# A change to a kernel

A Trainium2 kernel in raw Bass. Each change is traced through the code before it is run; then its result is given, and at the end why.

## The inputs

From the reference program:

~~~python
D_MODEL = 1024
BATCH = 1
SEQ = 256
DEPTH = 1
MEM_LEN = 256
MOBA_HEADS = 8
MOBA_HEAD_DIM = 64
MOBA_BLOCK = 256
MOBA_TOPK = 3
MOBA_Q_CHUNK = 32
RET_HEADS = 4
RET_QK_DIM = 128
RET_V_DIM = 128
RET_CHUNK = 128
ROPE_BASE = 10000.0
MEM_HEADS = 4
MEM_HEAD_DIM = 128
REL_BUCKETS = 32
REL_MAX_DIST = 2048
D_FF = 2816
CONV_WIDTH = 3
EPS = 1e-6
NEG_INF = -1e30
MOBA_W = MOBA_HEADS * MOBA_HEAD_DIM
RET_QK_W = RET_HEADS * RET_QK_DIM
RET_V_W = RET_HEADS * RET_V_DIM
MEM_W = MEM_HEADS * MEM_HEAD_DIM
IN_SIZES = (MOBA_W, MOBA_W, MOBA_W, RET_QK_W, RET_QK_W, RET_V_W, RET_V_W, MEM_W, D_MODEL, D_MODEL, D_MODEL)
IN_SPLIT_AT = tuple(int(s) for s in np.cumsum(IN_SIZES)[:-1])
D_IN = int(sum(IN_SIZES))
DEPTH_2 = 2
CHUNK = 64
RMS_EPS = 1e-6
M_HEADS = 4
M_HEAD_DIM = D_MODEL // 4
M_WIDTH = M_HEADS * M_HEAD_DIM
CONV_K = 4
P_GROUPS = 4
P_WINDOWS = (2, 4, 8, 16)
P_GROUP_DIM = D_MODEL // 4
P_WIDTH = P_GROUPS * P_GROUP_DIM
A_OUT_IN = M_WIDTH + P_WIDTH
C_HEADS = 8
def setup_inputs(seed=0):
    out = dict(first_inputs(seed))
    for name, value in second_inputs(seed + 1).items():
        if name != "x":
            out[name + "_2"] = value
    return out
def setup_inputs(seed=0):
    import zlib
    import numpy as np
    out = dict(_drawn_inputs(seed))
    spreads = {}
    factors = {'g_mix': 2.688,
     'ret_gn_gain': 5.795,
     'g_mem': 8.0,
     'g_ffn': 2.864,
     'conv_b': 2.73,
     'a_conv_b_2': 4.038,
     'a_head_norm_g_2': 7.662,
     'a_skip_2': 8.0,
     'c_norm_g_2': 8.0,
     'c_q_norm_g_2': 8.0,
     'c_kv_norm_g_2': 8.0,
     'c_qn_g_2': 8.0,
     'c_kn_g_2': 8.0}
    for name, (base, spread) in spreads.items():
        noise = np.random.default_rng([zlib.crc32(name.encode()), seed]).standard_normal(out[name].shape)
        drawn = base * np.exp(spread * noise) if base else spread * noise
        out[name] = jnp.asarray(drawn.astype(out[name].dtype))
    for name, factor in factors.items():
        out[name] = (out[name] * factor).astype(out[name].dtype)
    return out
~~~

## The kernel

This version passes the check below. Parts that the changes do not touch are left out, as marked.

~~~python
from contextlib import ExitStack
import numpy as np
import concourse.bass as bass
from concourse import mybir
F32 = mybir.dt.float32
F32R = mybir.dt.float32r
I32 = mybir.dt.int32
ALU = mybir.AluOpType
ACT = mybir.ActivationFunctionType
AX = mybir.AxisListType.X
P = 128
D = 1024
S = 256
# ... lines 14 to 23 left out
PHASES = [
    ("memkv", 4, 2, "act"), ("qkv", 16, 8, "mix"), ("z", 12, 6, "act"), ("br", 6, 6, "dve"),
    ("wout", 4, 2, "res"), ("up", 22, 22, "dve"), ("down", 11, 2, "res"),
    ("xp", 4, 2, "act"), ("zp", 4, 4, "dve"), ("pool", 1, 4, "dve"), ("xm", 4, 4, "dve"),
    ("om", 4, 2, "act"), ("wv", 1, 2, "act"), ("wq", 1, 4, "act"), ("wk", 1, 4, "act"),
    ("zm", 4, 4, "dve"), ("aout", 8, 2, "res"),
# ... lines 30 to 34 left out
def plan():
    at, first, chunks = 0, {}, []
    count = {"act": 0, "dve": 0, "res": 0}
    parts = 0
    for name, np_, nc_, owner in PHASES:
        first[name] = (at, len(chunks))
        for c in range(nc_):
            o = owner if owner != "mix" else ("dve" if c == GR else "act")
            count[o] += 2 if o == "res" else 1
# ... lines 44 to 53 left out
            chunks.append((o, count[o], end, parts if inside else None))
# ... lines 55 to 57 left out
def p0(name):
    return FIRST[name][0]
# ... lines 60 to 78 left out
ML0 = p0("zm")
# ... lines 80 to 93 left out
def head_at(n):
    for kind, start, count in (("moba", MOBA0, MOBA_H), ("ret", RET0, RET_H), ("mem", MEM0, MEM_H)):
        if start <= n < start + count:
# ... lines 97 to 100 left out
LATE_SPLIT = (p0("up"), p0("xp") - 1, p0("xp"), p0("xp") + 1, p0("cu") - 1, p0("cu"), p0("cu") + 1)
# ... lines 102 to 106 left out
def program(nc, ins, out):
    ctx = ExitStack()
    with ctx:
# ... lines 110 to 127 left out
        [[x1hi, x1lo], [zm, pe_t, qpe], [pe_q], [_x1, memt], [sq]] = overlay(
            16384, [("x1hi", [P, KB, S], F32R), ("x1lo", [P, KB, S], F32R)],
            [("zm", [P, KB, S], F32), ("pe_t", [P, 2, 4 * P], F32), ("qpe", [P, T, MLA_H, 64], F32)],
# ... lines 131 to 133 left out
        [[tok], [hthi, htlo, gbuf, ubuf, gfin],
         [ybhi, yblo, om, xmhi, xmlo, v_ml, xc], [_1, _2, _3, q_ml, k_ml], [_4, _5, _6, xp, zp],
         [cz, qn_c, qp_c, kn_c, v_c, kpe, cu, cqhi, cqlo], [_7, _8, _9, _10, _11, _12, ohi, olo]] = overlay(
            57344,
            [("tok", [P, 14, T, 512], F32)],
            [("hthi", [P, FB, S], F32R), ("htlo", [P, FB, S], F32R),
             ("gbuf", [P, 2, 2, S], F32), ("ubuf", [P, 2, 2, S], F32), ("gfin", [P, D], F32)],
# ... lines 141 to 145 left out
            [("f4", [P, PIECE], F32), ("f5", [P, PIECE], F32), ("f6", [P, PIECE], F32),
             ("xp", [P, T, D], F32), ("zp", [P, KB, S], F32)],
# ... lines 148 to 202 left out
        s_mm = sem("piece_multiplied")
# ... lines 204 to 207 left out
        s_kt, s_hg, s_diag, s_rm, s_rrow, s_tap, s_tapx, s_zd = (sem(n) for n in (
# ... lines 209 to 211 left out
        s_dve = sem("dve_own_order")
# ... lines 213 to 228 left out
        s_tanh, s_cv, s_gelu, s_h, s_hhi, s_hlo = (sem(n) for n in (
# ... lines 230 to 257 left out
        def pcol(name, i=0):
            a = PCOL[name][0] + i
            return par[:, a:a + 1]
        hc = lambda i: half[:, i:i + 1]
        def wait_chunk(eng, c):
            _, _, piece, part = CHUNKS[c]
            if part is None:
                eng.wait_ge(s_mm, piece + 1)
            else:
                eng.wait_ge(s_part, part)
        def chunk_free(eng, c):
            if c >= 0:
                eng.wait_ge(s_emptied[CHUNKS[c][0]], CHUNKS[c][1])
        def bank(c, t=0):
            return G[2 * (c % 2) + t]
        def fills(name):
            base, kb = TURN[name]
            return base, (kb + 1) // 2, kb
        DEST = {"ya": (x1hi, x1lo, 0),
                "yr": (x1hi, x1lo, 4), "ym": (x0hi, x0lo, 4), "merged": (x0hi, x0lo, 0),
                "ffn": (x1hi, x1lo, 0), "ml": (x0hi, x0lo, 0), "mla": (x0hi, x0lo, 0),
                "ckv": (cqhi, cqlo, 0), "cq": (cqhi, cqlo, 2)}
        GAIN = {"ffn": "g_ffn", "ml": "a_norm", "mla": "c_norm",
                "ckv": "ckv_norm", "cq": "cq_norm"}
        def gain(name, kb):
            if name in GAIN:
                return pcol(GAIN[name], kb)
            if name == "yr":
                return hc(kb)
            return 0.5 if name == "merged" else 1.0
        def turn_bank(name, i):
            return A[0] if name in ("ya", "yr", "ym") else A[i]
        def turn_source(name, t, kb):
            c = slice(kb * P, kb * P + P)
            if name in TURNED_FROM:
                return (xn if name == "ml" else xres)[:, t, c]
            if name in CU:
                a = CU[name][0] + kb * P
                return cu[:, t, a:a + P]
            if name in ("ya", "yr", "ym"):
                return tok[:, {"ya": 0, "yr": 3, "ym": 7}[name], t, c]
            return tok[:, 10 + kb // 4, t, (kb % 4) * P:(kb % 4) * P + P]
        def turn_steps(p):
            found = [("cq", range(2))] if p == CQ_STEP else []
            for n, s in (("ya", 26), ("yr", 28), ("ym", 32)):
                if p in (s, s + 1):
                    found.append((n, [p - s]))
            return found
        def wait_residual(eng, name, h, t):
# ... lines 307 to 312 stand in the diff
        block = ctx.enter_context(nc.Block())
        @block.sync
        def _(sp):
            sp.dma_start(par[:, :], ins["params"]).then_inc(s_par, 16)
            for n in range(2):
                sp.dma_start(memt[:, 4 * n:4 * n + 4, :].rearrange("p k s -> p (k s)"),
                             ins["memt"][:, n * 4 * S:n * 4 * S + 4 * S]).then_inc(s_memt[n], 16)
            for p in range(RING):
                sp.dma_start(raw[:, p, :], ins["weights"][p]).then_inc(s_piece[p], 16)
                if p == 0:
                    sp.dma_start(tok[:, 12:14, :, :].rearrange("p a b c -> p (a b c)"), ins["mem"])\
                        .then_inc(s_mem, 16)
                if p == 1:
                    sp.dma_start(xt[:, :, :].rearrange("p k s -> p (k s)"), ins["xt"]).then_inc(s_xt, 16)
            sp.dma_start(ident[:, :], ins["ident"]).then_inc(s_ident, 16)
            rounds = NPIECES // RING
            with sp.Fori(1, rounds) as r:
                for j in range(RING):
                    sp.wait_ge(s_lo, r * RING + (j + 1 - RING))
                    sp.dma_start(raw[:, j, :], ins["weights"][bass.ds(r * RING + j, 1)]
                                 .rearrange("a p n -> p (a n)")).then_inc(s_piece[j], 16)
            for p in range(rounds * RING, NPIECES):
                sp.wait_ge(s_lo, p - RING + 1)
                sp.dma_start(raw[:, p % RING, :], ins["weights"][p]).then_inc(s_piece[p % RING], 16)
            for t in range(T):
                for h in range(2):
                    sp.wait_ge(s_out, 2 * t + h + 1)
                    sp.dma_start(out[t * P:t * P + P, h * 512:h * 512 + 512],
                                 xres[:, t, h * 512:h * 512 + 512]).then_inc(s_store, 16)
            sp.wait_ge(s_store, 64)
        @block.tensor
        def _(pe):
            mm = nc.tensor.matmul
            def passes(o, xh, xl, wh, wl, start, stop):
                mm(o, xh, wh, start=start, stop=False)
                mm(o, xh, wl, start=False, stop=False)
                return mm(o, xl, wh, start=False, stop=stop)
            def passes_t(o, xh, xl, wh, wl, start, stop):
                mm(o, wh, xh, start=start, stop=False)
                mm(o, wh, xl, start=False, stop=False)
                return mm(o, wl, xh, start=False, stop=stop)
            def piece_ready(p):
                pe.wait_ge(s_lo, p + 1)
            def tokens_piece(p, xh, xl, kbs, banks, width, first, last, mid=None):
                r = p % RING
                for t in range(T):
                    ts = slice(t * P, t * P + P)
                    for j, kb in enumerate(kbs):
# ... lines 361 to 459 left out
            def first_two_up(p):
                ffn = fills("ffn")[0]
                turn("ffn", (2, 3), (0,))
                for n in range(2):
                    chunk_free(pe, c0("up") + n - 2)
# ... lines 465 to 479 left out
            def half_block(p, n, b, kb):
                r = (p + n) % RING
                ws = slice(b * P + kb * 2 * P, b * P + kb * 2 * P + P)
                return passes_t(bank(c0("up") + n)[:, b * S:b * S + S], x1hi[:, kb, :], x1lo[:, kb, :],
# ... lines 484 to 794 left out
            for p in range(1, Z0):
# ... lines 796 to 822 left out
                if p in (p0("up") + 1, p0("down") + 10, p0("aout") + 7):
                    continue
# ... lines 825 to 836 left out
                elif (name, i_) == ("up", 0):
                    first_two_up(p)
                    continue
                elif (name, i_) in (("down", 9), ("aout", 6)):
                    last_two(p, name, i_)
                    continue
# ... lines 843 to 858 left out
                elif name in ("up", "zp", "xm", "zm"):
                    xh, xl = (x1hi, x1lo) if name == "up" else (x0hi, x0lo)
# ... lines 861 to 928 left out
        def _(act):
            count = [0]
            def order(i):
                count[0] += 1
                i.then_inc(s_act, 1)
                act.wait_ge(s_act, count[0])
# ... lines 935 to 975 left out
            def boundary(p):
# ... lines 977 to 985 left out
                if p == p0("up"):
# ... lines 987 to 1023 left out
            FREE = {"ya": p0("qkv"), "yr": p0("qkv"), "ym": p0("br"), "merged": p0("br"),
                    "ffn": p0("wout"), "ml": p0("up"), "mla": p0("cu") - 2, "ckv": p0("cu"), "cq": p0("cu")}
# ... lines 1026 to 1105 left out
            def xc_act(p):
                i = p - p0("xm") - 2
                if 0 <= i < 4:
                    act.wait_ge(s_tapx, i + 1)
# ... lines 1110 to 1114 left out
                i = p - p0("xm") - 3
                if 0 <= i < 4:
                    act.wait_ge(s_silu, i + 1)
                    if i == 0:
                        act.wait_ge(s_mm, p0("xm"))
# ... lines 1120 to 1149 left out
                if n == 2:
                    chunk_free(act, c0("uq") + 2)
                    i = nc.scalar.activation(cz[:, :, :].rearrange("p t d -> p (t d)"), qn_c[:, :, :, :].rearrange("p t h d -> p (t h d)"), ACT.Square)
                i.then_inc(s_csq, 1)
            def k_scale(h):
                if h >= MLA_H:
                    return
                act.wait_ge(s_crk, 1)
                for t in range(T):
                    i = nc.scalar.activation(kn_c[:, t, h, :], kn_c[:, t, h, :], ACT.Copy,
                                             scale=rqk[:, 1, t, h:h + 1])
                i.then_inc(s_ckn, 1)
            def z_tanh(n):
                act.wait_ge(s_csqr, 3)
                act.wait_ge(s_mm, Z0 + 2 * n + 2)
                for t in range(T):
                    i = nc.scalar.activation(cz[:, t, n * 512:n * 512 + 512], bank(c0("cz") + n, t)[:, :],
                                             ACT.Tanh, scale=hrstd[:, HALF["mla"], t:t + 1])
                i.then_inc(s_cz, 1)
            def mla_o_hi(h):
                act.wait_ge(s_ot, h + 1)
                if h == 0:
                    act.wait_ge(s_mm, Z0)
                nc.scalar.activation(ohi[:, h, :], A[0][:, 0:S], ACT.Copy, scale=0.5).then_inc(s_ohi, 1)
            def mla_tail():
                k_scale(0)
                k_scale(1)
                mla_squares(2)
                split(Z0 + 2)
                for e in range(14):
                    if e % 2 == 0:
                        split(piece_of(e) + 2)
                    if 4 <= e < MLA_H + 4:
                        mla_o_hi(e - 4)
                    if 2 <= e < MLA_H + 2:
                        act.wait_ge(s_lp, e - 1)
                        nc.scalar.copy(prob_t[:, e % 2, 0:TRI], A[2][:, 0:TRI]).then_inc(s_lpe, 1)
                    if e in (2, 6):
                        z_tanh((e - 2) // 4)
                    if 1 <= e < MLA_H + 1:
                        h = e - 1
                        act.wait_ge(s_lse, h + 1)
                        for t, (a, b) in enumerate(((0, P), (P, TRI))):
                            i = nc.scalar.activation(prob[:, h % 2, a:b], prob[:, h % 2, a:b], ACT.Exp,
                                                     bias=nmax[:, h % 4, t:t + 1], scale=1.0,
                                                     accum_out=psumr[:, h % 4, t:t + 1])
                        i.then_inc(s_lx, 1)
                    if e < 2:
                        for k in (2 * e, 2 * e + 1):
# ... lines 1199 to 1209 stand in the diff
                    if owner == "act" or (name, n) == ("qkv", GR):
                        wait_chunk(act, c)
                    if name in ("up", "xm", "zp", "zm"):
                        chunk_free(act, c)
                    if name in ("memkv", "qkv", "z"):
                        slot = {"memkv": (8, 9), "qkv": range(8), "z": (10, 11, 12, 13, 1, 2)}[name][n]
                        if (name, n) == ("qkv", GR):
                            for t in range(T):
                                i = nc.scalar.activation(tok[:, 11, t, :], bank(c, t)[:, :], ACT.Tanh,
                                                         scale=hrstd[:, HALF["mix"], t:t + 1])
                            i.then_inc(s_tanh, 1)
                            continue
                        if n == 0 and name != "z":
                            act.wait_ge(s_rs, RS[{"memkv": "mem", "qkv": "mix"}[name]])
                        if name == "z" and n == 1:
                            chunk_free(act, c0("qkv") + GR)
                        if name == "z" and n == 2:
                            act.wait_ge(s_rot, 1)
                        if name == "z" and n == 4:
                            act.wait_ge(s_jo, MOBA_H)
                        for t in range(T):
                            if name == "z":
                                done = nc.scalar.activation(tok[:, slot, t, :], bank(c, t)[:, :], ACT.Tanh,
                                                            scale=hrstd[:, HALF["mix"], t:t + 1])
                            else:
                                done = nc.scalar.activation(tok[:, slot, t, :], bank(c, t)[:, :], ACT.Copy,
                                                            scale=rs_col("mem" if name == "memkv" else "mix", t))
                    elif name == "up":
                        kind, i = n % 2, n // 2
                        buf = (gbuf, ubuf)[kind][:, i % 2, :, :]
                        if i >= 2:
                            act.wait_ge(s_hlo, i - 1)
                        for b in range(2):
                            blk = kind * FB + 2 * i + b
                            o = nc.scalar.activation(buf[:, b, :], u_up[:, n % 2, b, :], ACT.Identity,
                                                     bias=pcol("conv_b", blk), scale=pcol("conv_w", 88 + blk))
                        o.then_inc(s_cv, 1)
                    elif name == "xm":
                        for b in range(2):
                            blk = 2 * n + b
                            nc.scalar.activation(xc[:, blk, :], prob[:, n % 2, b * S:b * S + S], ACT.Identity,
                                                 bias=pcol("a_conv_b", blk), scale=pcol("a_conv_w", 24 + blk))
                        nc.scalar.copy(xmhi[:, 2 * n:2 * n + 2, :].rearrange("p k s -> p (k s)"),
                                       prob[:, n % 2, :]).then_inc(s_cv, 1)
                    elif name in ("zp", "zm"):
                        dst, z = (prob_t, zp) if name == "zp" else (pe_t, zm)
                        if n >= 2:
                            act.wait_ge(s_zd, (0 if name == "zp" else 4) + n - 1)
# ... lines 1258 to 1268 left out
                            act.wait_ge(s_yblo, 4)
                        for t in range(T):
                            done = nc.scalar.activation(om[:, t, n * 512:n * 512 + 512], bank(c, t)[:, :],
                                                        ACT.Tanh, scale=hrstd[:, HALF["ml"], t:t + 1])
                    elif name == "wv":
                        for t in range(T):
                            done = nc.scalar.copy(v_ml[:, t, n * 512:n * 512 + 512], bank(c, t)[:, :])
                    elif name in ("wq", "wk"):
                        dst = (q_ml if name == "wq" else k_ml)[:, 2 * n:2 * n + 2, :]
                        if name == "wq" and n == 0:
                            act.wait_ge(s_mm, p0("wv") + 1)
                        done = nc.scalar.activation(dst.rearrange("p k s -> p (k s)"), bank(c)[:, :],
                                                    ACT.Copy, scale=1.0 if name == "wq" else 1.0 / 16)
                    elif name == "cu":
                        a = (0, 320)[n]
                        if n == 0:
                            act.wait_ge(s_rs, RS["mla"])
                        for t in range(T):
                            done = nc.scalar.activation(cu[:, t, a:a + CUW[n]], bank(c, t)[:, 0:CUW[n]],
                                                        ACT.Copy, scale=rs_col("mla", t))
                    elif name == "uq":
                        if n == 0:
                            act.wait_ge(s_rs, RS["cq"])
                        dst = (qp_c[:, :, :, :], qn_c[:, :, 0:4, :], qn_c[:, :, 4:8, :])[n]
                        for t in range(T):
                            done = nc.scalar.activation(dst[:, t].rearrange("p h d -> p (h d)"), bank(c, t)[:, :],
                                                        ACT.Copy, scale=rs_col("cq", t))
                    elif name == "ukv":
                        if n == 0:
                            act.wait_ge(s_rs, RS["ckv"])
                        dst = (kn_c, kn_c, v_c, v_c)[n][:, :, 4 * (n % 2):4 * (n % 2) + 4, :]
                        for t in range(T):
                            done = nc.scalar.activation(dst[:, t].rearrange("p h d -> p (h d)"), bank(c, t)[:, :],
                                                        ACT.Copy, scale=rs_col("ckv", t))
                    if owner == "act":
                        done.then_inc(s_emptied["act"], 1)
            act.wait_ge(s_par, 16)
            input_hi("mem", (0, 1))
            act.dma_start(relb[0:32, :], ins["rel_bias"]).then_inc(s_rel, 16)
            act.dma_start(onehot[:, :], ins["onehot"]).then_inc(s_c1, 16)
            split_first()
            act.dma_start(xres[:, :, :].rearrange("p t d -> p (t d)"), ins["x"]).then_inc(s_x, 16)
            act.dma_start(decay[:, :, :].rearrange("p h n -> p (h n)"), ins["decay"]).then_inc(s_c1, 16)
            act.dma_start(rcos[:, :, :].rearrange("p t n -> p (t n)"), ins["rcos"]).then_inc(s_rc, 16)
            act.dma_start(rsin[:, :, :].rearrange("p t n -> p (t n)"), ins["rsin"]).then_inc(s_rc, 16)
            act.dma_start(wgate[:, :, :].rearrange("p k g -> p (k g)"), ins["wgate"]).then_inc(s_gat, 16)
            act.dma_start(posi[:, :], ins["positions"]).then_inc(s_pos, 16)
            input_hi("mem", (2, 3))
            split(1)
# ... lines 1318 to 1323 stand in the diff
                ml_act(p)
                xc_act(p)
                if p == 2:
                    input_hi("mix", range(4))
                if p == 20:
                    act.wait_ge(s_gat, 16)
                    nc.scalar.copy(wghi[:, :, :], wgate[:, :, :]).then_inc(s_gh, 1)
                if p == p0("aout") + 4:
                    mla_angles()
                boundary(p)
                for name, step in SCALED.items():
                    if step == p:
                        squares(name)
                for name, which in turn_steps(p):
                    turn_hi(name, which)
                if p == p0("up"):
                    act.dma_start(gfin[:, :], ins["gfin"]).then_inc(s_gfin, 16)
                    for dst, src in ((poolb[:, :, :, :].rearrange("p g t s -> p (g t s)"), "poolb"),
                                     (mtri[:, :], "mtri"), (mmla[:, :], "mmla"), (invf[:, :], "invf"),
                                     (sel[:, :, :].rearrange("p h n -> p (h n)"), "sel")):
# ... lines 1344 to 1356 stand in the diff
                    act.wait_ge(s_mixm, b + 1)
                    nc.scalar.copy(x1hi[:, 2 * b:2 * b + 2, :].rearrange("p k s -> p (k s)"),
                                   A[2 + b % 2][:, :]).then_inc(s_mixhi, 1)
                if p == p0("pool") + 1:
                    for g in range(4):
                        chunk_free(act, c0("pool") + g)
                        nc.scalar.copy(ybhi[:, 2 * g:2 * g + 2, :].rearrange("p k s -> p (k s)"),
                                       ybt[:, g, :]).then_inc(s_ybhi, 1)
                if p == p0("ukv") + 1:
# ... lines 1366 to 1372 stand in the diff
            V = nc.vector
            count = [0]
            def order(i):
                count[0] += 1
                i.then_inc(s_dve, 1)
                dve.wait_ge(s_dve, count[0])
            def split(p):
                if p >= NPIECES:
                    return
                dve.wait_ge(s_hi, p + 1)
                V.tensor_tensor(wlo[:, p % RING, :], raw[:, p % RING, :],
                                whi[:, p % RING, :].bitcast(F32), ALU.subtract).then_inc(s_lo, 1)
            def rsqrt(dst, src, over, w):
                v, u = rs_a[:, 0, 0:w], rs_a[:, 1, 0:w]
                order(V.tensor_scalar(v, src, over, EPS, ALU.mult, ALU.add))
                order(V.tensor_scalar(dst.bitcast(I32), v.bitcast(I32), 1, None, ALU.logical_shift_right))
                order(V.tensor_scalar(dst.bitcast(I32), dst.bitcast(I32), -1.0, float(0x5f3759df),
                                      ALU.mult, ALU.add))
                order(V.tensor_scalar(v, v, -0.5, None, ALU.mult))
                for n in range(3):
                    order(V.tensor_tensor(u, dst, dst, ALU.mult))
                    order(V.tensor_tensor(u, u, v, ALU.mult))
                    last = V.scalar_tensor_tensor(dst, u, 1.5, dst, ALU.add, ALU.mult)
                    if n < 2:
                        order(last)
                return last
            def normed(name):
                n = SUMS.index(name)
                dve.wait_ge(s_ss, n + 1)
                if name in CU:
                    rsqrt(rstd[:, 2 * n:2 * n + 2], stats[:, 2 * n:2 * n + 2],
                          1.0 / (CU[name][1] - CU[name][0]), 2).then_inc(s_rs, 1)
                    return
                last = rsqrt(rstd[:, 2 * n:2 * n + 2], stats[:, 2 * n:2 * n + 2], 1.0 / D, 2)
                if name == "mem":
                    last.then_inc(s_rs, 1)
                    return
                order(last)
                V.tensor_scalar(hrstd[:, HALF["mix"], :], rstd[:, 2 * n:2 * n + 2], 0.5, None, ALU.mult)\
                    .then_inc(s_rs, 1)
            def two(tile, name):
                n = 2 * SUMS.index(name)
                return tile[:, n:n + 2]
            def summed(name):
                dve.wait_ge(s_ss, SUMS.index(name) + 1)
                order(V.tensor_tensor(two(stats, name), hs[:, HS[name], :, 0], hs[:, HS[name], :, 1], ALU.add))
            def diagonal(name):
                for t in range(T):
# ... lines 1421 to 1455 left out
            def boundary(p):
# ... lines 1457 to 1466 left out
                if p == p0("up"):
# ... lines 1468 to 1476 left out
                    residual("down", 1, 0)
                if p == p0("xp"):
                    residual("down", 1, 1)
                    split(p + 1)
                    norm_final()
                    split(p + 2)
                if p == p0("xp") + 1:
                    turn_lo("ml", (2, 3))
                    split(p + 2)
                    norm_ml()
                if p == p0("xp") + 2:
                    for t in range(T):
                        V.tensor_scalar(xres[:, t, :], xn[:, t, :], rs_col("final", t), None, ALU.mult)
                if p == p0("cu") - 2:
                    residual("aout", 0, 0)
                    residual("aout", 0, 1)
                if p == p0("cu") - 1:
                    turn_lo("mla", (0, 1))
                    residual("aout", 1, 0)
                if p == p0("cu"):
                    residual("aout", 1, 1)
                    split(p + 1)
                    split(p + 2)
                if p == p0("cu") + 1:
                    turn_lo("mla", (2, 3))
                    norm_mla()
                    split(p + 2)
                if p == p0("cu") + 3:
                    turn_lo("ckv", (0,))
            def tap_up(n):
                kind, k = n % 2, n // 2
                dve.wait_ge(s_cv, n + 1)
                taps(u_up[:, n % 2, :, :], (gbuf, ubuf)[kind][:, k % 2, :, :],
                     [lambda b, j=j: pcol("conv_w", j * 44 + kind * FB + 2 * k + b) for j in (1, 0)],
                     (1, 2)).then_inc(s_tap, 1)
            def tap_xm(n):
                dve.wait_ge(s_cv, 22 + n + 1)
                k = slice(2 * n, 2 * n + 2)
                V.tensor_tensor(xmlo[:, k, :].rearrange("p k s -> p (k s)"), prob[:, n % 2, :],
                                xmhi[:, k, :].rearrange("p k s -> p (k s)").bitcast(F32), ALU.subtract)\
                    .then_inc(s_xmlo, 1)
                taps(prob[:, n % 2, :].rearrange("p (b s) -> p b s", b=2), xc[:, k, :],
                     [lambda b, j=j: pcol("a_conv_w", j * 8 + 2 * n + b) for j in (2, 1, 0)],
                     (1, 2, 3)).then_inc(s_tapx, 1)
            def tanh_gate(name, n):
                dve.wait_ge(s_tanh, (1 if name == "zp" else 5) + n + 1)
                dst, th = (zp, prob_t) if name == "zp" else (zm, pe_t)
                z = dst[:, 2 * n:2 * n + 2, :].rearrange("p k s -> p (k s)")
# ... lines 1525 to 1532 stand in the diff
                            tap_xm(n)
                        else:
                            tanh_gate(name, n)
            def input_lo(name, pairs):
                src, hi, lo, col, n = (memt, x1hi, x1lo, "g_mem", 0) if name == "mem" else (
                    xt, x0hi, x0lo, "g_mix", 4)
                for i in pairs:
                    dve.wait_ge(s_inhi, n + i + 1)
                    for kb in (2 * i, 2 * i + 1):
                        last = V.scalar_tensor_tensor(lo[:, kb, :], src[:, kb, :], pcol(col, kb),
                                                      hi[:, kb, :].bitcast(F32), ALU.mult, ALU.subtract)
                    last.then_inc(s_inlo, 1)
            def split_first():
                dve.wait_ge(s_hi0, 1)
                V.tensor_tensor(wlo[:, 0, 0:D], raw[:, 0, 0:D], whi[:, 0, 0:D].bitcast(F32),
                                ALU.subtract).then_inc(s_lo0, 1)
                dve.wait_ge(s_hi, 1)
                V.tensor_tensor(wlo[:, 0, D:PIECE], raw[:, 0, D:PIECE], whi[:, 0, D:PIECE].bitcast(F32),
                                ALU.subtract).then_inc(s_lo, 1)
            def turn_lo(name, which):
                base, _, kbs = fills(name)
                hi, lo, d0 = DEST[name]
                for i in which:
                    dve.wait_ge(s_thi, base + i + 1)
                    b, m = turn_bank(name, i), min(2, kbs - 2 * i)
                    for j in range(m):
                        if isinstance(gain(name, 0), float):
                            if j:
                                continue
                            k = slice(d0 + 2 * i, d0 + 2 * i + 2)
                            args = (lo[:, k, :].rearrange("p k s -> p (k s)"), b[:, :], gain(name, 0),
                                    hi[:, k, :].rearrange("p k s -> p (k s)").bitcast(F32))
                        else:
                            k = d0 + 2 * i + j
                            args = (lo[:, k, :], b[:, j * S:j * S + S], gain(name, 2 * i + j),
                                    hi[:, k, :].bitcast(F32))
                        last = V.scalar_tensor_tensor(*args, ALU.mult, ALU.subtract)
                    last.then_inc(s_tlo, 1)
            def head_dve(p):
                if head_at(p - 3):
                    kind, h = head_at(p - 3)
                    j = job(kind, h)
                    dve.wait_ge(s_jo, j + 1)
                    if kind == "ret":
                        for t in range(T):
                            i = V.bn_stats(bn[:, t, :], A[3][:, t * P:t * P + P])
                        order(i)
                        for t in range(T):
# ... lines 1581 to 1651 left out
            def ml_dve(p):
# ... lines 1653 to 1684 left out
                if 2 <= e < ML_H + 2:
# ... lines 1686 to 1693 left out
                    V.tensor_tensor(xc[:, 2 * h:2 * h + 2, :], xc[:, 2 * h:2 * h + 2, :],
                                    zm[:, 2 * h:2 * h + 2, :], ALU.mult).then_inc(s_mya, 1)
# ... lines 1696 to 1701 left out
            def xc_dve(p):
                i = p - p0("xm") - 2
# ... lines 1704 to 1709 left out
                i = p - p0("xm") - 3
# ... lines 1711 to 1818 left out
                        h = e - 4
                        dve.wait_ge(s_ohi, h + 1)
                        V.scalar_tensor_tensor(olo[:, h, :], A[0][:, 0:S], 0.5, ohi[:, h, :].bitcast(F32),
                                               ALU.mult, ALU.subtract).then_inc(s_olo, 1)
                    if 1 <= e < MLA_H + 1:
                        mla_bias(e - 1)
                    if e < MLA_H:
                        mla_copy(e)
                    if e == 0:
                        mla_q()
                    if e % 2 == 0:
                        split(piece_of(e) + 2)
                for t in range(T):
                    for h in range(2):
                        dve.wait_ge(s_co, 2 * t + h + 1)
                        x = xres[:, t, h * 512:h * 512 + 512]
                        V.tensor_tensor(x, out_bank(t, h)[:, :], x, ALU.add).then_inc(s_out, 1)
            def taps(u, buf, cols, shifts):
                for s_, col in zip(shifts, cols):
                    for b in range(2):
                        i = V.scalar_tensor_tensor(buf[:, b, s_:S], u[:, b, 0:S - s_], col(b),
                                                   buf[:, b, s_:S], ALU.mult, ALU.add)
                    if s_ != shifts[-1]:
                        order(i)
                return i
            def empty(p):
                for c, (owner, number, end, part) in enumerate(CHUNKS):
                    if end != p or owner != "dve":
                        continue
                    name = [n for n, *_ in PHASES if c0(n) <= c][-1]
                    n = c - c0(name)
                    wait_chunk(dve, c)
                    if name == "qkv":
                        dve.wait_ge(s_tanh, 1)
                        for t in range(T):
                            i = V.scalar_tensor_tensor(tok[:, 6, t, :], tok[:, 11, t, :], 1.0, bank(c, t)[:, :],
                                                       ALU.add, ALU.mult)
                    elif name == "br":
                        br, half_ = divmod(n, 2)
                        zs = ((10, 11), (12, 13), (1, 2))[br][half_]
                        chunk_free(dve, c0("z") + 2 * br + half_)
                        for t in range(T):
                            i = V.scalar_tensor_tensor(tok[:, zs, t, :], tok[:, zs, t, :], 1.0, bank(c, t)[:, :],
                                                       ALU.add, ALU.mult)
                        if br >= 1:
                            order(i)
                            m = 10 + half_
                            i = V.tensor_tensor(tok[:, m, :, :], tok[:, m, :, :], tok[:, zs, :, :], ALU.add)
# ... lines 1867 to 1872 stand in the diff
                               "zm": lambda: zm[:, 2 * n:2 * n + 2, :]}[name]()
                        i = V.tensor_tensor(dst, bank(c)[:, :].rearrange("p (b s) -> p b s", b=2),
                                            rrow[:, :].unsqueeze(1).broadcast_to([P, 2, S]), ALU.mult)
                    elif name == "pool":
                        for b in range(2):
                            blk = 2 * n + b
                            i = V.scalar_tensor_tensor(ybt[:, n, b * S:b * S + S], bank(c)[:, b * S:b * S + S],
                                                       hc(4 + blk), zp[:, blk, :], ALU.mult, ALU.mult)
                    i.then_inc(s_emptied["dve"], 1)
            dve.wait_ge(s_par, 16)
            for o, (name, w) in ((0, ("gn", 4)), (4, ("pool_scale", 8)), (12, ("skip", 8))):
                a = PCOL[name][0]
                i = V.tensor_scalar(half[:, o:o + w], par[:, a:a + w], 0.5, None, ALU.mult)
            order(i)
            input_lo("mem", (0, 1))
            split_first()
            input_lo("mem", (2, 3))
            split(1)
# ... lines 1891 to 1899 stand in the diff
                gates_dve(p)
                if p == 2:
                    input_lo("mix", range(4))
                if p == 20:
                    dve.wait_ge(s_gh, 1)
                    V.tensor_tensor(wglo[:, :, :], wgate[:, :, :], wghi[:, :, :].bitcast(F32),
                                    ALU.subtract).then_inc(s_gl, 1)
                if p == p0("aout") - 1:
                    angles()
                boundary(p)
                for name, step in SCALED.items():
                    if step == p:
                        normed(name)
                for name, which in turn_steps(p):
                    turn_lo(name, which)
                if p0("pool") - 3 <= p <= p0("pool"):
                    b = p - (p0("pool") - 3)
                    dve.wait_ge(s_mixhi, b + 1)
                    V.tensor_tensor(x1lo[:, 2 * b:2 * b + 2, :].rearrange("p k s -> p (k s)"),
                                    A[2 + b % 2][:, :],
                                    x1hi[:, 2 * b:2 * b + 2, :].rearrange("p k s -> p (k s)").bitcast(F32),
                                    ALU.subtract).then_inc(s_mixlo, 1)
                if p == p0("ukv"):
                    mla_pe_k()
                if p == p0("uq") + 2:
                    mla_q_pe()
                empty(p)
            mla_tail()
        @block.gpsimd
        def _(pool):
            Q = nc.gpsimd
            count = [0]
            def order(i):
                count[0] += 1
                i.then_inc(s_pool, 1)
                pool.wait_ge(s_pool, count[0])
            Q.memset(relw[32:33, :, :], 1.0).then_inc(s_memset, 1)
            pool.wait_ge(s_memset, 1)
            pool.wait_ge(s_rel, 16)
            for h in range(MOBA_H):
                if h >= 2:
                    pool.wait_ge(s_rb, h - 1)
                Q.tensor_copy(relw[0:32, h % 2, :], relb[0:32, h:h + 1].broadcast_to([32, P])).then_inc(s_rbw, 1)
                if h >= 1:
                    pool.wait_ge(s_rbs, h)
                    pool.dma_start(scratch[h - 1].rearrange("(p n) -> p n", p=P), brows[:, (h - 1) % 2, :])\
                        .then_inc(s_rbd[(h - 1) % 2], 16)
            pool.wait_ge(s_rbs, MOBA_H)
# ... lines 1948 to 1971 left out
            for i in range(11):
                u = ubuf[:, i % 2, :, :]
                pool.wait_ge(s_gelu, i + 1)
                pool.wait_ge(s_tap, 2 * i + 2)
                Q.tensor_tensor(u, gbuf[:, i % 2, :, :], u, ALU.mult).then_inc(s_h, 1)
# ... lines 1977 to 2138 left out
~~~

## The check

Each version is built for the chip and then run in the instruction-level simulator with its race detector on. The run must end, and the outputs must be finite and agree with the reference within bounds. A version can fail by a data race, a semaphore race, a deadlock, NaN or inf, wrong values, a read of memory that it has not written, or a refusal by the build. The simulator fills memory that was never written with NaN and refuses most reads of bytes that still belong to an earlier tile.

## Change 1, to the kernel above

~~~diff
--- before.py
+++ after.py
@@ -307,6 +307,11 @@
             eng.wait_ge(s_res, RES[name] + 2 * h + t + 1)
         def out_bank(t, h):
             return G[2 * ((c0("cz") + t) % 2) + h]
+        def late_chunks(name, p, count):
+            n = p - p0(name) - 2
+            if name == "zp" and n == 2:
+                return (2, 3)
+            return (n,) if 0 <= n < (3 if name == "zp" else count) else ()
         def rs_col(name, t):
             n = 2 * SUMS.index(name) + t
             return rstd[:, n:n + 1]
@@ -1199,11 +1204,13 @@
                             act.wait_ge(s_lpt, k + 1)
                             nc.scalar.copy(pe_q[:, k, :], A[3 - k % 2][:, :]).then_inc(s_ltp, 1)
                     k_scale(e + 2)
-            def empty(p):
+            def empty(p, late):
                 for c, (owner, number, end, part) in enumerate(CHUNKS):
                     if end != p:
                         continue
                     name = [n for n, *_ in PHASES if c0(n) <= c][-1]
+                    if late != (name in ("up", "xm", "zp", "zm")):
+                        continue
                     n = c - c0(name)
                     done = None
                     tanh_to = lambda t: prob_t[:, t, :]
@@ -1318,6 +1325,7 @@
             for p in range(Z0):
                 if p not in LATE_SPLIT:
                     split(p + 2)
+                empty(p - 1, True)
                 for h in rel_heads(p):
                     rel_copy(h)
                 head_act(p)
@@ -1344,13 +1352,13 @@
                         act.dma_start(dst, ins[src]).then_inc(s_c2, 16)
                 gates_act(p)
                 i = p - p0("up")
-                if 2 < i < 24 and i % 2 == 1:
-                    act.wait_ge(s_h, (i - 1) // 2)
-                    k = i - 3
+                if 3 < i < 25 and i % 2 == 0:
+                    act.wait_ge(s_h, (i - 2) // 2)
+                    k = i - 4
                     nc.scalar.copy(hthi[:, k:k + 2, :], ubuf[:, (k // 2) % 2, :, :]).then_inc(s_hhi, 1)
-                if 0 < i < 23 and i % 2 == 1:
-                    act.wait_ge(s_tap, i)
-                    g = gbuf[:, (i // 2) % 2, :, :]
+                if 1 < i < 23 and i % 2 == 0:
+                    act.wait_ge(s_tap, i - 1)
+                    g = gbuf[:, (i // 2 - 1) % 2, :, :]
                     nc.scalar.activation(g, g, ACT.Gelu).then_inc(s_gelu, 1)
                 if p0("pool") - 3 <= p <= p0("pool"):
                     b = p - (p0("pool") - 3)
@@ -1366,7 +1374,7 @@
                     mla_squares(0)
                 if p == p0("uq") + 1:
                     mla_squares(1)
-                empty(p)
+                empty(p, False)
             mla_tail()
         @block.vector
         def _(dve):
@@ -1525,8 +1533,7 @@
                 V.scalar_tensor_tensor(z, th[:, n % 2, :], 1.0, z, ALU.add, ALU.mult).then_inc(s_zd, 1)
             def late(p):
                 for name, count_ in (("up", 22), ("xm", 4), ("zp", 4), ("zm", 4)):
-                    n = p - p0(name) - 1
-                    if 0 <= n < count_:
+                    for n in late_chunks(name, p, count_):
                         if name == "up":
                             tap_up(n)
                         elif name == "xm":
@@ -1867,6 +1874,8 @@
                     elif name in ("up", "xm", "zp", "zm"):
                         if n == 0 and name in ("up", "zp"):
                             dve.wait_ge(s_rrow, 1 if name == "up" else 2)
+                        if n >= 2 and name in ("up", "xm"):
+                            dve.wait_ge(s_tap if name == "up" else s_tapx, n - 1)
                         dst = {"up": lambda: u_up[:, n % 2, :, :],
                                "xm": lambda: prob[:, n % 2, :].rearrange("p (b s) -> p b s", b=2),
                                "zp": lambda: zp[:, 2 * n:2 * n + 2, :],
@@ -1891,9 +1900,9 @@
             for p in range(Z0):
                 if p == p0("uq"):
                     mla_k()
+                late(p)
                 if p not in LATE_SPLIT:
                     split(p + 2)
-                late(p)
                 head_dve(p)
                 ml_dve(p)
                 xc_dve(p)
~~~

### Trace

1. The diff, in order.
- Hunk 1 adds `late_chunks`: index `n = p - p0(name) - 2` (was `- 1`); for "zp" it yields 0, 1, then (2, 3) together.
- Hunk 2 gives ScalarE's `empty` a flag that separates "up", "xm", "zp", "zm" from the other phases.
- Hunk 3 adds `empty(p - 1, True)` after ScalarE's `split(p + 2)`, so those chunks are handled one step later. It touches, among others, `gbuf`, `ubuf`, `u_up`, `xc`, `xmhi`, `prob`, `prob_t`, `pe_t`, `zp`, `zm`, `s_cv`, `s_tanh`, `s_hlo`, `s_zd`.
- Hunk 4 moves the `hthi` copy (`s_h`, `s_hhi`) and the Gelu (`s_tap`, `s_gelu`) from odd to even `i`.
- Hunk 5 limits the end-of-step call to `empty(p, False)`.
- Hunk 6 makes VectorE's `late` use `late_chunks`.
- Hunk 7 adds a wait on `s_tap`/`s_tapx` before VectorE overwrites `u_up` or `prob`.
- Hunk 8 puts `late(p)` before VectorE's `split(p + 2)`.

2. When a chunk ends. Take `i = p - p0("up")`. The computation of `end` is in lines left out. The passing code fixes it from below: ScalarE waits `s_tap >= i` at odd `i` before its own `empty(p)`, and `tap_up(i - 1)` needs `s_cv >= i`. So chunk `n` is activated by step `n`. With 22 pieces for 22 chunks, chunk `n` ends at `i = n`. After the change ScalarE activates chunk `n` at the start of step `n + 1`, and VectorE taps it at the start of step `n + 2`.

3. Gelu count. The new condition is `1 < i < 23 and i % 2 == 0`.
- i = 2: `s_tap >= 1`, slot `(1 - 1) % 2 = 0`, pair 0. `tap_up(0)` runs at VectorE's step 2 and needs `s_cv >= 1`, given at ScalarE's step 1.
- i = 12: `s_tap >= 11`, slot 1, pair 5.
- i = 22: `s_tap >= 21`, slot `10 % 2 = 0`, pair 10.
The values 2, 4, …, 22 are 11 trips, equal to GpSimd's `range(11)`. The bound 23 still admits the last pair, so `s_gelu` reaches 11.

4. `hthi` copy. The new condition is `3 < i < 25`, even.
- i = 4: `s_h >= 1`, `k = 0`, `ubuf` slot 0.
- i = 14: `s_h >= 6`, `k = 10`, slot 1.
- i = 24: `s_h >= 11`, `k = 20`, slot 0.
That is 11 copies. GpSimd's trip j waits `s_gelu >= j + 1` (step 2j + 2) and `s_tap >= 2j + 2` (`tap_up(2j + 1)` at VectorE's step 2j + 3). Both come before step 2j + 4 and depend on nothing in it.

5. The wait on `s_hlo`. In the "up" branch, `act.wait_ge(s_hlo, i - 1)` guards pair index ≥ 2, for the g chunk as well as the u chunk. Does the `hthi` copy it depends on still precede it in ScalarE's stream?
- Before: chunk 4 (g, pair 2) ran at the end of step 4 with `s_hlo >= 1`; the copy of pair 0 ran at step 3.
- After: chunk 4 runs at the start of step 5; the copy of pair 0 runs at step 4. Chunk 20 runs at the start of step 21 with `s_hlo >= 9`; pair 8 is copied at step 20.
ScalarE's own order holds. The producer of `s_hlo` is not printed. VectorE's per-step calls `head_dve`, `ml_dve`, `xc_dve`, `gates_dve` do not name it, and GpSimd's loop continues into lines left out, so its step cannot be fixed from the printed code.

6. Reuse of `u_up`. VectorE's `empty` writes `u_up[:, n % 2]` for chunk `n` at the end of step `n`. Readers of chunk `n - 2` are ScalarE's Identity and `tap_up(n - 2)`, which now sits at the start of the same step. The new line `dve.wait_ge(s_tap ..., n - 1)` passes only after `tap_up(n - 2)` completes. That tap waited `s_cv >= n - 1`, carried by the last ScalarE read. For n = 2 the wait is 1; for n = 21 it is 20, raised by `tap_up(19)` at step 21. For "xm", n = 2 waits `s_tapx >= 1` from `tap_xm(0)` earlier in the step. Each awaited increment is issued earlier on the same queue, so this cannot hang, and the overwrite is ordered.

7. `late` before `split`. VectorE at step p waits for ScalarE's activation of chunk `p - 2`, issued at the start of ScalarE's step p − 1. ScalarE's activation at step p waits `chunk_free(act, c)` for VectorE's `empty(p - 1)`, which needs TensorE's piece p − 1, which needs `s_lo >= p`, from `split` at step p − 3. All these edges lead from step p back to step p − 1 or earlier. The tail: `first_two_up` may end chunks 0 and 1 together; its body is partly left out, and a common end at i = 1 would contradict step 2's bound only for chunk 0.

8. "zp". Set i = p − p0("zp"). ScalarE handles chunk n at step n + 1 and for n ≥ 2 waits `s_zd >= n - 1`. Chunk 2 at step 3 needs `tanh_gate(0)` at VectorE's step 2. Chunk 3 at step 4 needs `tanh_gate(1)` at step 3. At VectorE's step 4, which is `p0("pool")`, both gates 2 and 3 run; gate 3 waits `s_tanh >= 5`, raised at the start of ScalarE's step 4. VectorE's `empty(p0("pool"))` reads `zp` at the end of that step, after both gates. Formerly gate 3 also sat in step 4, ahead of `split`'s successor calls in the same way. `s_tanh` order stays qkv, zp, zm.

9. "xm" against `xc_act`. With i = p − p0("xm"), `xc_act` at step i = 2 waits `s_tapx >= 1`. `tap_xm(0)` runs at the start of VectorE's step 2 and needs `s_cv >= 23`, raised at ScalarE's step 1. At step 5 it waits `s_tapx >= 4`; `tap_xm(3)` needs `s_cv >= 26`, raised at the start of ScalarE's step 4. No cycle appears. `xc_dve` follows `late` within the step.

10. Neighbours of the moved blocks.
- `xmhi` and `xc` share the overlay with `xp`, `zp` and `ybhi`; writing later cannot precede readers that earlier writing already followed.
- `xmlo` chunk 3 is now written at `p0("om") + 1`, before "wv"; TensorE's waits on `s_xmlo` are left out.
- `tanh_gate("zm", 3)` moves to `p0("aout") + 1`. `ml_dve` multiplies `xc` by `zm[:, 2h:2h + 2]` for `2 <= e`; with `ML0 = p0("zm")` and h = e − 2, gate h runs at the start of that same step, before `ml_dve`. The definition of `h` and any wait on `s_zd` there are left out.
- `hthi` block 20 is written at "down" piece 2, long before the last "down" piece would use it; TensorE's wait is left out.

11. Weighing. Counts of `s_gelu`, `s_hhi`, `s_tap`, `s_zd` and `s_tanh` are unchanged, and every printed wait is fed from an earlier point. The riskiest new access is VectorE's overwrite of `u_up`/`prob` in the step of the tap, closed by the new `s_tap`/`s_tapx` wait. What remains possible is a race on `zm` between `tanh_gate` and `ml_dve`, now in one step, then a hang through the unprinted `s_hlo` producer. Neither follows from the printed lines, so the version is expected to pass.

Verdict before the run: it passes the check (chance of passing: 57 in 100).

### Result

The version passed the check.

## Why change 1 passed

A near version failed with a data race:

~~~text
RaceCondition: Single-core race (core 0)
WRITE(u_up) without proper synchronization with prior op READ(u_up) which is DVE instruction #337, but this WRITE is only synchronized with DVE instructions through #336.
Prior Instruction I-6853 : DVE TensorScalarPtr wait:S[dve_own_order]>=137 out=[dt.float32@gbuf_set+2:[[1024, 128], [1, 254]]] in=[dt.float32@u_up_set:[[1024, 128], [1, 254]], dt.float32@par_set+28:[[421, 128], [1, 1]], dt.float32@gbuf_set+2:[[1024, 128], [1, 254]]] op0=AluOpType.mult reverse0=False op1=AluOpType.add reverse1=False apply_transpose=False is_tensor_scalar_addr=False is_scalar_tensor_tensor=True is_tensor_tensor_scan=False negate_second_output=False 
[cut]
~~~

From that version to this one:

~~~diff
--- before.py
+++ after.py
@@ -1875,4 +1875,6 @@
                         if n == 0 and name in ("up", "zp"):
                             dve.wait_ge(s_rrow, 1 if name == "up" else 2)
+                        if n >= 2 and name in ("up", "xm"):
+                            dve.wait_ge(s_tap if name == "up" else s_tapx, n - 1)
                         dst = {"up": lambda: u_up[:, n % 2, :, :],
                                "xm": lambda: prob[:, n % 2, :].rearrange("p (b s) -> p b s", b=2),
~~~

The easiest place to break was the reuse of the two `u_up` slots. VectorE's `empty` writes chunk n into slot `n % 2`, which `tap_up(n - 2)` reads. In the passing kernel that tap ran one step earlier, and the `order(i)` inside `tap_up(n - 1)` stood between it and the write. The change moves `tap_up(n - 2)` into the step of the write. `taps` calls `order(i)` only `if s_ != shifts[-1]`, so the shift-2 reads are covered by no wait. `dve.wait_ge(s_tap if name == "up" else s_tapx, n - 1)` closes this, because `s_tap` is raised by the tap's last instruction.

The near version lacks that line. Its message names I-6853, which writes `gbuf_set+2` over 254 elements and reads `u_up_set`: the first shift-2 tap, likely of chunk 0 against the write of chunk 2. The write is synchronized only through #336, and this read is #337.

The rule comes from the message: for the race detector, issue order on VectorE does not order a write after an earlier read. The Trainium skill, "VectorE: DVE Perf Modes", measures stale data for same-engine read-after-write and does not cover write-after-read. The `prob` case without the `s_tapx` wait is not run on its own, and the chip is not run.

The trace in hindsight. The forecast was right. Step 6 decided it: it named the overwrite of `u_up` in the tap's own step and the new wait that orders it, with correct values 1 for n = 2 and 20 for n = 21. Step 2 inferred chunk ends from printed waits, since the lines that compute `end` are left out; those waits give a latest step for the even chunks, not the bound from below that its wording suggests. Step 7 guessed at `first_two_up`. Step 5 could not place the `s_hlo` producer. Step 10 assumed h = e − 2 and left TensorE's waits unseen. The result settles, for the simulator, both doubts of step 11: no race on `zm` between `tanh_gate` and `ml_dve`, and no hang through `s_hlo`.

To carry over. When a reader of a two-slot buffer is delayed into the step that rewrites its slot on the same engine, find the wait that used to lie between the last read and the write, and check that one still covers the last read.
